# A change to a kernel

A Trainium2 kernel in raw Bass. Each change is traced through the code before it is run; then its result is given, and at the end why.

## The inputs

From the reference program:

~~~python
D_MODEL = 1024
BATCH = 1
SEQ = 256
DEPTH = 2
HEAD_DIM_ATTN = 64
N_HEADS_SB = 8
N_HEADS_DIL = 8
WIDTH_SB = N_HEADS_SB * HEAD_DIM_ATTN
WIDTH_DIL = N_HEADS_DIL * HEAD_DIM_ATTN
ATTN_WIDTH = WIDTH_SB + WIDTH_DIL
DIL_CONFIGS = ((128, 1), (512, 4), (2048, 16))
Q_BLOCK = 128
NUM_BUCKETS = 32
MAX_DISTANCE = 2048
N_HEADS_MLSTM = 8
HEAD_DIM_MLSTM = D_MODEL // N_HEADS_MLSTM
MLSTM_WIDTH = N_HEADS_MLSTM * HEAD_DIM_MLSTM
MLSTM_CHUNK = 128
CONV_WIDTH = 4
FORGET_BIAS_LO = 3.0
FORGET_BIAS_HI = 6.0
D_FF = 2816
N_EVEN = (DEPTH + 1) // 2
N_ODD = DEPTH // 2
EPS = 1e-6
N_EVEN_2 = (DEPTH + 1) // 2
N_ODD_2 = DEPTH // 2
HEAD_DIM = 64
NEG = -1e30
BIG = 1e30
NORM_EPS = 1e-6
N_BUCKETS = 32
MAX_DISTANCE_2 = 1024
N_BIAS_HEADS = 8
NSA_HEADS = 8
NSA_KV_HEADS = 2
NSA_GROUP = NSA_HEADS // NSA_KV_HEADS
CMP_LEN = 32
CMP_STRIDE = 16
CMP_HIDDEN = 256
SLC_BLOCK = 64
SLC_TOPN = 16
NSA_WINDOW = 512
NSA_QBLOCK = 128
MOBA_HEADS = 8
MOBA_BLOCK = 256
MOBA_TOPK = 3
MLA_HEADS = 4
def setup_inputs(seed=0):
    out = dict(first_inputs(seed))
    for name, value in second_inputs(seed + 1).items():
        if name != "x":
            out[name + "_2"] = value
    return out
def setup_inputs(seed=0):
    import zlib
    import numpy as np
    out = dict(_drawn_inputs(seed))
    spreads = {}
    factors = {'mlstm_head_g': 3.473,
     'rel_table_2': 3.129,
     'final_norm_2': 8.362,
     'norm_mix_2': 8.0,
     'norm_ffn_2': 3.498,
     'nsa_pos_k_2': 8.0,
     'nsa_pos_v_2': 8.0,
     'nsa_ck_w1_2': 4.53,
     'nsa_ck_w2_2': 5.074,
     'mla_q_norm_2': 8.0,
     'mla_kv_norm_2': 8.0,
     'mla_w_q_up_2': 3.111,
     'swa_sinks_2': 46.57}
    for name, (base, spread) in spreads.items():
        noise = np.random.default_rng([zlib.crc32(name.encode()), seed]).standard_normal(out[name].shape)
        drawn = base * np.exp(spread * noise) if base else spread * noise
        out[name] = jnp.asarray(drawn.astype(out[name].dtype))
    for name, factor in factors.items():
        out[name] = (out[name] * factor).astype(out[name].dtype)
    return out
~~~

## The kernel

This version passes the check below. Parts that the changes do not touch are left out, as marked.

~~~python
import math
from contextlib import ExitStack
import numpy as np
import concourse.bass as bass
from concourse import mybir
F32 = mybir.dt.float32
F32R = mybir.dt.float32r
ALU = mybir.AluOpType
ACT = mybir.ActivationFunctionType
AX = mybir.AxisListType
P = 128
T = 256
TT = T // P
D = 1024
KT = D // P
# ... lines 16 to 23 left out
NCMP = 15
# ... lines 25 to 28 left out
GAINBUFS = 4
# ... lines 30 to 41 left out
C_IDENT = 0
# ... lines 43 to 46 left out
C_AFTER = C_CAUSAL + W3
C_ONES = C_AFTER + P
# ... lines 49 to 51 left out
C_EPS = C_LOWER + 16
# ... lines 53 to 56 left out
NCONST = C_BLOCK + H
# ... lines 58 to 62 left out
    for at, mask in ((C_STICK, np.where(j > p, 0, NEG)), (C_MINCL, j >= p)):
# ... lines 64 to 98 left out
def build(nc, I, out):
    ctx = ExitStack()
    with ctx:
        def sb(name, shape, dt=F32):
            return ctx.enter_context(nc.sbuf_tensor(name, shape, dt))
        def sem(name):
            return ctx.enter_context(nc.semaphore(name))
# ... lines 106 to 112 left out
        nrm = sb("nrm", [P, TT, D])
        xh = sb("xh", [P, KT, T], F32R)
        xl = sb("xl", [P, KT, T], F32R)
        const = sb("const", [P, NCONST])
        gain = [sb(f"gain{i}", [P, D]) for i in range(GAINBUFS)]
# ... lines 118 to 135 left out
        stat = sb("stat", [P, 8])
        order = sb("group_order", [P, 4], mybir.dt.int32)
        psum = ctx.enter_context(nc.psum_tensor("psum", [P, 8, 512], F32))
# ... lines 139 to 159 left out
        dve_step = sem("dve_step")
        const_in = sem("const_in")
        x_in = sem("x_in")
        gain_in = [sem(f"gain{i}_in") for i in range(GAINBUFS)]
        gain_used = sem("gain_used")
# ... lines 165 to 174 left out
        spread_pe = sem("vectors_spread")
        squared = sem("squared")
        turned = sem("turned")
        turn_high = sem("turn_high")
        turn_low = sem("turn_low")
# ... lines 180 to 186 left out
        p_turned = sem("p_turned")
        p_read_act, p_read_dve = sem("p_read_act"), sem("p_read_dve")
        zeroed = sem("keys_padded")
        headout = sem("headout")
        out_done = sem("out_done")
        x_added = sem("x_added")
        tile_done = sem("token_tile_done")
        scaled = sem("outputs_scaled")
        normed = sem("normed")
        gate_copied = sem("gate_copied")
        def trio(name):
            return sem(name + "_pe"), sem(name + "_act"), sem(name + "_dve")
        setup_pe, setup_act, setup_dve = trio("setup")
        pad_dve, pad_act = sem("padding_dve"), sem("padding_act")
        stick_pe, stick_act, stick_dve = trio("stick")
        gates_pe, gates_act, gates_dve = trio("gates")
        ml_pe, ml_act, ml_dve = trio("mlstm")
        comp_pe, comp_act, comp_dve = trio("compress")
        cmp_pe, cmp_act, cmp_dve = trio("cmp")
        lat_pe, lat_act, lat_dve = trio("latent")
        route_pe, route_act, route_dve = trio("router")
# ... lines 208 to 219 left out
        ident = const[:, C_IDENT:C_IDENT + P]
# ... lines 221 to 244 left out
        GU, DN, GUM = (KT, 256), (2, D), (KT // 2, FE)
# ... lines 246 to 298 left out
        M_PRE, M_V = 0, 4096
# ... lines 300 to 309 left out
        def t2(at, scale=1.0):
            return [("TT", 0, 256, big[:, at:at + 512], scale)]
        def zpad(tile, pairs, scale=1.0):
# ... lines 313 to 346 left out
        PROJ_AT, at = {}, 0
# ... lines 348 to 374 left out
        def soft(products, pair, v, heads, dv, dst, bias=True, scale=1.0, pad=None, gate=None, added=False):
            return dict(products=products, pair=pair, v=v, heads=heads, pairs=heads // 2, dv=dv, dst=dst, bias=bias,
                        scale=scale, pad=pad, gate=gate, added=added)
        SOFT = {
# ... lines 379 to 387 left out
            "mla": soft(mla_heads, next_to, lambda h, t: vmla[:, t, h, P:2 * P], MH, P, 0, bias=False,
                        scale=192.0 ** -0.5),
# ... lines 390 to 394 left out
        at, steps = 0, 0
# ... lines 396 to 404 left out
        STAGES = []
# ... lines 406 to 413 left out
        for layer in range(2):
# ... lines 415 to 422 left out
            if layer == 0:
# ... lines 424 to 426 left out
                mixer_end(I["attn_w_out"][0], ("residual", "norm", 1.0))
            else:
                w = I["mlstm_w_in"][0]
                add("project", "mlstm", pieces=[("one", cols(w, 4 * D, 16), (KT, 16))] + linear_slots(w, [256] * 16))
                add("mlstm", gains=1)
                mixer_end(I["mlstm_w_out"][0], ("residual", "norm", 1.0))
            add("norm", None, gains=1)
            add("turn")
            add("ffn", FC, pieces=[("ffn", (layer, 1), FC)])
            add("residual", "norm", 0.5, gains=1)
        for layer in range(2):
            add("norm", "ada", gains=3)
# ... lines 439 to 451 left out
            add("norm", "ada", gains=3)
            add("turn")
            add("router")
            add("moe", layer, pieces=[("moe", layer, None)])
            add("residual", "gate", None, gains=1)
        add("final", gains=1)
        SLOT_OF, PREVIOUS, USES = [], [], []
        for kind, _, more in stream:
            slots = RING + 1 if kind == "moe" else RING
            for _ in range(6 * E if kind == "moe" else 3 * more if kind == "ffn" else 1):
# ... lines 462 to 467 left out
        for name, _, _ in STAGES:
            INSTANCE.append(seen.get(name, 0))
            seen[name] = INSTANCE[-1] + 1
        GAINS = []
        for layer in range(2):
            g = [I["norm_g"][layer, j] for j in range(6)]
            GAINS += g[0:3] + ([I["mlstm_head_g"][0]] if layer == 1 else []) + g[3:6]
        for layer in range(2):
            for name, m in (("norm_mix_2", 0), ("norm_ffn_2", 3)):
# ... lines 477 to 482 stand in the diff
        ADA_PIECES = {1: (0,), 2: (1, 2), 3: (3,), 4: (4, 5), 5: (6,), 6: (7, 8), 7: (9,), 8: (10, 11)}
        ADA_TURNS = {0: [(0, 0)], 1: [(0, 3)], 2: [(1, 0)], 3: [(1, 3)]}
        JOINED = [s > 0 and (name, STAGES[s - 1][0]) in (("norm", "residual"), ("final", "residual"),
                                                         ("turn", "norm"), ("ffn", "turn"), ("project", "turn"), ("moe", "router"), ("router", "turn"),
                                                         ("latent", "project"),
                                                         ("ffn", "setup"),
                                                         ("residual", "ffn"), ("residual", "outproj"),
                                                         ("residual", "moe"))
                  for s, (name, _, _) in enumerate(STAGES)] + [False]
        CROSSED = [3 * (s - sum(JOINED[1:s + 1])) for s in range(len(STAGES) + 1)]
# ... lines 493 to 497 left out
        def ran(s, *names):
            return sum(n in names for n, _, _ in STAGES[:s])
        block = ctx.enter_context(nc.Block())
        @block.sync
        def _(sp):
            def load(n, src, shape):
                if USES[n] > 1:
                    sp.wait_ge(piece_used, PREVIOUS[n] + 1)
                sp.dma_start(slot(n, shape), src).then_inc(loaded[SLOT_OF[n]], 16)
# ... lines 507 to 518 left out
            sp.dma_start(const[:, :], I["const"]).then_inc(const_in, 16)
# ... lines 520 to 532 left out
                        load(n + m, moe_piece(which, what, half, group[q % 4] * 4 + q // 4),
                             DN if which == "d" else GUM)
                    n += 6 * E
        @block.gpsimd
        def _(pool):
            def load_gain(k):
                if k >= GAINBUFS:
# ... lines 540 to 546 stand in the diff
                               bass.AP(rowbuf.tensor, at, [[W3 - 1, P], [P * W3, H], [1, T]])).then_inc(bias_in, 16)
                pool.dma_start(biasT[:, :, 0:P],
                               bass.AP(rowbuf.tensor, at + P, [[W3 - 1, P], [P * W3, H], [1, P]])).then_inc(bias_in, 16)
            def pad_keys(tile):
                tile = tile.rearrange("p (n h t) -> p n h t", h=2, t=T)
                for half in range(2):
                    pool.memset(tile[64 * half:64 * half + 64, :, 1 - half, :], 0.0).then_inc(zeroed, 1)
            def small_in(dst, src):
                pool.dma_start(dst, src).then_inc(extra_in, 16)
            def row(ap):
                return ap.rearrange("(a n) -> a n", a=1)
            def adaln(layer, first):
                w = I["ada_w_2"][layer].rearrange("(k p) (s r n) -> s r p k n", p=P, r=4, n=256)
                bias = I["ada_b_2"][layer:layer + 1, :].rearrange("a (s n) -> s a n", s=6)
# ... lines 561 to 564 left out
                def load_ada_bias(turn):
                    pool.dma_start(ada_bias, bias[first + turn]).then_inc(ada_bias_in, 16)
# ... lines 567 to 603 left out
            for s, (name, args, used) in enumerate(STAGES):
# ... lines 605 to 612 left out
                if name == "project" and args[0] != "attn":
                    pool.wait_ge(turn_low, 4 * ran(s, "turn"))
# ... lines 615 to 655 left out
        SQ0, n_sq = [], 0
        for name, args, _ in STAGES:
# ... lines 658 to 664 left out
        SPREAD0 = [sum(a[0] in ("ada", "gate") for n, a, _ in STAGES[:s] if n in ("norm", "residual"))
# ... lines 666 to 684 left out
        def wait_tile(eng, s, t):
            if t == 0:
                eng.wait_ge(tile_done, ran(s, "residual") + 1)
            elif STAGES[s - 1][0] == "moe":
                eng.wait_ge(returned, WINDOWS * ran(s, "moe"))
# ... lines 690 to 694 left out
        GAIN0 = [sum(u for _, _, u in STAGES[:s]) for s in range(len(STAGES))]
# ... lines 696 to 698 left out
        def wait_gain(eng, g):
            eng.wait_ge(gain_in[g % GAINBUFS], 16 * (g // GAINBUFS + 1))
# ... lines 701 to 749 left out
        def _(pe):
            def mm(out_, lhsT, rhs, start, stop, **kw):
                return pe.matmul(out_, lhsT, rhs, start=start, stop=stop, **kw)
            def piece_in(n):
                pe.wait_ge(loaded[SLOT_OF[n]], slot_count(n))
            def used(last, n):
                last.then_inc(piece_used, 1)
                pe.wait_ge(piece_used, n + 1)
                pe.nop().then_inc(split, 1)
# ... lines 759 to 767 left out
            xs = (xh, xl)
            def x_half(s, half):
                pe.wait_ge(turn_low, 4 * (ran(s, "turn") - 1) + 3 + half)
            def setup(s, k):
                pe.wait_ge(extra_in, EXTRA["setup"])
                pe.transpose(psum[:, 0, 0:8], aux[0:8, 16:144], ident[0:8, 0:8])
# ... lines 774 to 776 left out
            def turn_pads():
                pe.wait_ge(setup_dve, 3)
                for i in range(2):
                    for t in range(TT):
                        lo, at = 383 - P * t, 32 * i + 8 * t
                        pe.transpose(psum[:, 4, at:at + 8], pad_m[i][:, lo + 1:lo + 1 + P], ident[0:8, 0:8])
                        last = pe.transpose(psum[:, 4, at + 16:at + 24], pad_b[i][:, lo:lo + P], ident[0:8, 0:8])
                last.then_inc(setup_pe, 1)
            def flip_pads():
                pe.wait_ge(setup_dve, 4)
                mm(psum[:, 5, 0:64], const[:, C_FLIP:C_FLIP + P], small[:, S_PAD:S_PAD + 64], True, True)\
                    .then_inc(setup_pe, 1)
            def turn(s, k):
                for q in range(4):
                    t, half = q // 2, q % 2
                    if JOINED[s] and half == 0:
                        pe.wait_ge(normed, 2 * ran(s, "norm") - 2 + t + 1)
                    if q == 2 and STAGES[s + 1][0] == "router":
# ... lines 795 to 801 stand in the diff
                for kt in range(KT):
                    if kt % 4 == 0:
                        pe.wait_ge(turn_low, 4 * turn_ + 2 * t + kt // 4 + 1)
                    last = three(psum[0:E, 0, tokens], both((rw_high, rw_low), slice(0, P), slice(E * kt, E * kt + E)),
                                 both(xs, slice(0, P), kt, tokens), kt == 0, kt == KT - 1)
                return last
            def ffn(s, k, chunks):
# ... lines 809 to 811 left out
                def gate_up_products(c):
                    if c >= 2:
                        pe.wait_ge(hidden, h0 + steps * (c - 1))
                    for which, bank in (("g", GB + c % 2), ("u", UB + c % 2)):
# ... lines 816 to 818 left out
                        for f in range(2):
                            for kt in range(KT):
                                if c == 0 and which == "g" and f == 0 and kt % 4 == 0:
                                    x_half(s, kt // 4)
                                last = three(psum[:, bank, f * T:(f + 1) * T],
                                             both(w, slice(0, P), kt, slice(f * P, (f + 1) * P)),
                                             both(xs, slice(0, P), kt, slice(0, T)), kt == 0, kt == KT - 1)
                        last.then_inc(piece_used, 1)
                def down_products(c):
# ... lines 828 to 831 left out
                    def product(f, t, half):
                        return three(psum[:, 2 * t + half, :],
                                     both(h, slice(0, P), f, slice(t * P, (t + 1) * P)),
                                     both(w, slice(0, P), f, slice(half * 512, (half + 1) * 512)),
# ... lines 836 to 988 left out
            def turn_gates():
                pe.wait_ge(extra_in, EXTRA["mlstm"])
                pe.wait_ge(proj_read, PROJ_AT["mlstm"] + 1)
                pe.transpose(psum[:, 4, 0:64], aux[0:64, 16:144], ident[0:64, 0:64])
                for t in range(TT):
                    for i in range(2):
                        at = S_MG + 16 * t + 8 * i
                        last = pe.transpose(psum[0:8, 5 + i, t * P:(t + 1) * P], small[:, at:at + 8], ident)
                last.then_inc(gates_pe, 1)
            def gate_columns():
                pe.wait_ge(gates_act, 2)
                for t in range(TT):
                    pe.transpose(psum[:, 7, 8 * t:8 * t + 8], aux[0:8, A_G + t * P:A_G + (t + 1) * P], ident[0:8, 0:8])
                    last = pe.transpose(psum[:, 7, 16 + 8 * t:24 + 8 * t],
                                        aux[0:8, A_F + t * P:A_F + (t + 1) * P], ident[0:8, 0:8])
                last.then_inc(gates_pe, 1)
            def mlstm(s, k):
                def products(h):
                    if h >= 2:
                        pe.wait_ge(ml_dve, 4 * (h - 1))
                    mm(psum[:, h % 2, 0:T], spread(ident[0:8, h], 1, P), aux[0:8, A_L:A_L + T], True, True)\
# ... lines 1010 to 1022 left out
                for h in range(H):
                    if h + 1 < H:
                        products(h + 1)
                    values(h)
            def spread_vector(g, bank):
                wait_gain(pe, g)
                for half in range(2):
# ... lines 1030 to 1041 stand in the diff
                if k == 0:
                    turn_pads()
                if kind == "gate":
                    spread_vector(GAIN0[s], 4).then_inc(spread_pe, 1)
            def turn_positions():
                pe.wait_ge(extra_in, EXTRA["even"])
                pe.transpose(psum[:, 7, 0:32], aux[0:32, 0:P], ident[0:32, 0:32])
                pe.transpose(psum[:, 7, 32:64], aux[0:32, P:2 * P], ident[0:32, 0:32]).then_inc(comp_pe, 1)
            def hidden_blocks(s, part):
# ... lines 1051 to 1055 left out
                for kt in range(KT):
                    j = half * KT + kt
                    last = mm(psum[0:30, 7, 256 * i:256 * i + 256], blocksF[i][:, j, :, :], w[:, kt, :], j == 0, j == 15)
                used(last, n)
            def compressed(s, i):
                if i < 2:
                    hidden_blocks(s, 2 + i)
                if i == 3:
                    pe.wait_ge(comp_act, 1)
                    for part in range(4):
                        at = N_U + P * part
                        last = pe.transpose(psum[:, 7, part * 30:(part + 1) * 30], big[0:30, at:at + P],
                                            ident[0:30, 0:30])
# ... lines 1069 to 1089 left out
                if i == 7:
                    pe.wait_ge(cmp_act, 1)
                    for t in range(TT):
                        last = pe.transpose(psum[:, 7, t * P:(t + 1) * P], cS[:, t].rearrange("p h n -> p (h n)"), ident)
# ... lines 1094 to 1098 left out
            def latent(s, k):
# ... lines 1100 to 1125 left out
                pe.nop().then_inc(piece_used, 2)
                pe.nop().then_inc(split, 2)
# ... lines 1128 to 1136 left out
            def router(s, k):
                route_products(ran(s, "turn") - 1, 1).then_inc(route_pe, 1)
# ... lines 1139 to 1153 left out
            def gather(k, part):
                _, first, width, banks, per = gather_parts(part)
# ... lines 1156 to 1323 left out
            fns = {"setup": setup, "turn": turn, "ffn": ffn, "moe": moe, "project": project, "outproj": outproj,
                   "stick": stick, "soft": soft_attention, "mlstm": mlstm, "norm": norm,
                   "residual": residual, "latent": latent, "router": router}
            pe.wait_ge(const_in, 16)
            for s, (name, args, _) in enumerate(STAGES):
# ... lines 1329 to 1332 left out
        def _(act):
            steps = [0]
            def link(ins):
                steps[0] += 1
                ins.then_inc(act_step, 1)
                act.wait_ge(act_step, steps[0])
            def high_part(n, shape):
# ... lines 1340 to 1343 left out
                act.activation(wh[n % PARTS][:, 0:w], ring[SLOT_OF[n]][:, 0:w], ACT.Copy).then_inc(high, 1)
            def root_mean(ss, n, halved=False):
                scale, bias = (4.0 / n, C_EPS4) if halved else (1.0 / n, C_EPS)
                return act.activation(ss, ss, ACT.Sqrt, scale=scale, bias=const[:, bias:bias + 1])
# ... lines 1348 to 1354 left out
                act.activation(wide_at(PAD_AE, 2048), wide_at(PAD_AE, 2048), ACT.Exp).then_inc(setup_act, 1)
            def norm(s, k, m):
                if s == 0:
                    act.wait_ge(x_in, 16)
                for t in range(TT):
                    if JOINED[s]:
# ... lines 1361 to 1367 stand in the diff
                    act.activation(xh[:, f:f + 4, (q // 2) * P:(q // 2 + 1) * P],
                                   psum[:, q, :].rearrange("p (a b) -> p a b", a=4), ACT.Copy).then_inc(turn_high, 1)
                    if STAGES[s + 1][0] == "router" and q % 2:
                        token_rows(s, q // 2)
            def token_rows(s, t):
                if t == 1:
                    link(act.activation(stat[:, 7:8], const[:, C_EPS:C_EPS + 1], ACT.Sigmoid))
                act.wait_ge(normed, 2 * ran(s, "norm") - 2 + t + 1)
                act.activation(rows_h[:, t, :].rearrange("p (k q) -> p k q", k=KT),
                               nrm[:, t, :].rearrange("p (q k) -> p k q", k=KT), ACT.Copy).then_inc(rows_high, 1)
# ... lines 1378 to 1401 left out
            def scale_ada(q0, j):
                act.wait_ge(ada_in[j % 2], 32 * q0 + 16 * (j // 2 + 1))
                piece = ada_w[j % 2]
                for kk in range(KT):
                    ins = act.activation(piece[:, kk, :], piece[:, kk, :], ACT.Copy, scale=ccol[:, kk:kk + 1])
# ... lines 1407 to 1410 left out
            def moe(s, k, layer):
# ... lines 1412 to 1416 left out
                def gather_copies(part):
                    (hi, _), _, width, banks, per = gather_parts(part)
# ... lines 1419 to 1433 left out
                def hidden_high(q):
                    for w in windows_of(q):
# ... lines 1436 to 1438 left out
                        act.activation(hh[w == 1][:, :, :].rearrange("p f t -> p (f t)"), psum[:, UA[w == 1], :],
                                       ACT.Copy).then_inc(moe_high, 1)
# ... lines 1441 to 1445 left out
                def outputs_high(w):
# ... lines 1447 to 1449 left out
                    act.activation(y_h[w % 2], y_sum[w], ACT.Copy).then_inc(y_high, 1)
# ... lines 1451 to 1473 left out
                for side in range(2):
                    at = slice(256 * side, 256 * side + 256)
                    act.wait_ge(half_added, 2 * k + side + 1)
                    act.activation(y_h[0][:, at], y_sum[WINDOWS - 1][:, at], ACT.Copy).then_inc(half_high, 1)
            def project(s, k, name):
                widths = WIDTHS[name]
                act.wait_ge(ada_out, 16 * {"attn": 3, "mlstm": 9}.get(name, 12))
                for j, pieces in enumerate(PROJ[name]):
# ... lines 1482 to 1485 left out
                    for kind, c, m, dst, scale in pieces:
                        if kind == "N":
                            src = psum[:, b, at:at + TT * m].rearrange("p (t w) -> p t w", t=TT)
                            at += TT * m
                        elif kind == "V":
                            src = psum[:, b, 0:512].rearrange("p (t h w) -> p t h w", t=TT, h=2)
                        elif kind == "TT":
                            src = psum[:, b, 0:512]
                        elif kind == "T":
                            src = psum[0:m, b, at:at + T]
                            at += T
                        elif kind == "Z":
                            n = m // P
                            both_ = dst.rearrange("p (j h t) -> p j h t", j=n, h=2)
                            src = psum[:, b, at:at + n * T].rearrange("p (j t) -> p j t", j=n)
                            act.activation(both_[0:64, :, 0, :], src[0:64], ACT.Copy, scale=scale)
                            dst, src = both_[64:P, :, 1, :], src[64:P]
                            at += n * T
                        else:
                            dst = dst.rearrange("p (i o t) -> p i o t", i=2, o=2)
                            src = psum[64:P, b, :].rearrange("p (i t) -> p i t", i=2)
                            act.activation(dst[:, :, 1, :], src, ACT.Copy, scale=scale)
                            dst, src = dst[:, :, 0, :], psum[0:64, b, :].rearrange("p (i t) -> p i t", i=2)
# ... lines 1509 to 1517 left out
            def latent_roots():
# ... lines 1519 to 1526 left out
                root_mean(stat[:, 2:4], P).then_inc(lat_act, 1)
            def gates(j):
                l, f = aux[0:8, A_L:A_L + T], aux[0:8, A_F:A_F + T]
                if j == 3:
# ... lines 1531 to 1533 left out
                    act.activation(l, l, ACT.Ln, bias=ones[0:8, :]).then_inc(gates_act, 1)
                if j == 5:
                    act.wait_ge(gates_dve, 8)
                    act.activation(f, f, ACT.Exp, scale=-1.0).then_inc(gates_act, 1)
# ... lines 1538 to 1546 left out
            def residual(s, k, kind, coef):
                if kind == "norm":
                    for t in range(TT):
                        wait_tile(act, s, t)
                        act.activation(sq[:, :], psum[:, 2 * t:2 * t + 2, :].rearrange("p b w -> p (b w)"),
                                       ACT.Square, accum_out=stat[:, t:t + 1]).then_inc(summed, 1)
                        act.wait_ge(summed, 2 * NORMED[s] + t + 1)
                        root_mean(stat[:, t:t + 1], D, halved=coef == 0.5).then_inc(squared, 1)
                else:
                    act.wait_ge(spread_pe, SPREAD0[s] + 1)
                    act.activation(gain[GAIN0[s] % GAINBUFS][:, :], psum[:, 4:6, :].rearrange("p b w -> p (b w)"),
                                   ACT.Copy).then_inc(gate_copied, 1)
            def stick(s, k):
# ... lines 1560 to 1564 left out
                for p in range(H // 2):
                    sp = wide[:, 1, 2 * p:2 * p + 2, :]
                    act.activation(sp, sp, ACT.Ln, bias=ones).then_inc(stick_act, 1)
# ... lines 1568 to 1573 left out
            def soft_attention(s, k, names):
                run = pairs_of(names)
                for i, (name, p) in enumerate(run):
# ... lines 1577 to 1587 left out
                    act.activation(PT[0][:, :], psum[:, 2, 0:W3], ACT.Copy).then_inc(p_read_act, 1)
# ... lines 1589 to 1601 left out
            def mlstm(s, k):
# ... lines 1603 to 1611 left out
                for h in range(H):
                    act.wait_ge(ml_dve, 4 * h + 2)
                    act.activation(mE[h % 2], mE[h % 2], ACT.Exp, scale=-1.0).then_inc(ml_act, 1)
# ... lines 1615 to 1623 left out
                act.activation(den, den, ACT.Sqrt, scale=1.0 / P).then_inc(ml_act, 1)
# ... lines 1625 to 1632 left out
            def router(s, k):
# ... lines 1634 to 1636 left out
            def final(s, k):
# ... lines 1638 to 1643 left out
            for s, (name, args, _) in enumerate(STAGES):
                if name in fns:
                    fns[name](s, INSTANCE[s], *args)
                if name in ("ffn", "moe", "outproj"):
                    act.activation(stat[:, 7:8], const[:, C_EPS:C_EPS + 1], ACT.Sqrt)
                boundary(act, s + 1)
            act.dma_start(out.rearrange("(t p) d -> p t d", p=P), nrm[:, :, :]).then_inc(out_done, 16)
            act.wait_ge(out_done, 16)
        @block.vector
        def _(dve):
            steps = [0]
            def link(ins):
                steps[0] += 1
                ins.then_inc(dve_step, 1)
                dve.wait_ge(dve_step, steps[0])
            def mark(ins, signal, value):
                ins.then_inc(signal, 1)
                dve.wait_ge(signal, value)
            def tt(out_, a, b, op):
                return dve.tensor_tensor(out_, a, b, op)
            def setup(s, k):
# ... lines 1665 to 1670 left out
                tt(rw_low[:, :], small[:, S_RW:S_RW + P], rw_high[:, :].bitcast(F32), ALU.subtract)
# ... lines 1672 to 1684 left out
                for i in range(2):
                    tt(pad_a[i], pad_m[i][:, 0:512], pad_m[i][:, 1:513], ALU.subtract)
                    ins = tt(pad_e[i], pad_b[i], pad_m[i][:, 1:513], ALU.subtract)
# ... lines 1688 to 1693 left out
            def copy_pads():
                dve.wait_ge(setup_pe, 2)
                mark(dve.tensor_copy(small[:, S_PAD:S_PAD + 64], psum[:, 4, 0:64]), setup_dve, 4)
            def place_pads():
                dve.wait_ge(setup_pe, 3)
                link(dve.tensor_copy(small[:, S_PAD:S_PAD + 64], psum[:, 5, 0:64]))
# ... lines 1700 to 1706 stand in the diff
                for t in range(TT):
                    if m is None:
                        if JOINED[s]:
                            dve.wait_ge(x_added, 2 * ran(s, "residual") - 2 + t + 1)
                        tt(nrm[:, t, :], x[:, t, :], gain[g % GAINBUFS][:, :], ALU.mult)
                    dve.wait_ge(squared, SQ0[s] + t + 1)
                    link(dve.reciprocal(stat[:, t:t + 1], stat[:, t:t + 1]))
                    if m is None:
                        ins = dve.tensor_scalar(nrm[:, t, :], nrm[:, t, :], stat[:, t:t + 1], None, ALU.mult)
                    else:
                        ins = dve.scalar_tensor_tensor(out=nrm[:, t, :], in0=x[:, t, :], scalar=stat[:, t:t + 1],
                                                       in1=gain[g % GAINBUFS][:, :], op0=ALU.mult, op1=ALU.mult)
                    done = 2 * (ran(s, "norm", "final")) + t + 1
                    if m is None:
                        mark(ins, normed, done)
                    else:
                        link(ins)
                        dve.wait_ge(spread_pe, SPREAD0[s] + 1)
                        link(dve.scalar_tensor_tensor(out=nrm[:, t, :], in0=scale, scalar=1.0,
                                                      in1=nrm[:, t, :], op0=ALU.add, op1=ALU.mult))
                        mark(tt(nrm[:, t, :], nrm[:, t, :], shift, ALU.add), normed, done)
                for _ in range(1 if m is None else 3):
                    dve.nop().then_inc(gain_used, 1)
# ... lines 1730 to 1735 stand in the diff
                    dve.wait_ge(turn_high, 4 * k + q + 1)
                    tt(xl[place], psum[:, q, :].rearrange("p (a b) -> p a b", a=4), xh[place].bitcast(F32),
                       ALU.subtract).then_inc(turn_low, 1)
            def low_part(s, n, shape):
                dve.wait_ge(high, SPLIT0[s] + n - PIECE0[s] + 1 - unsplit_until(n))
                w = shape[0] * shape[1]
                tt(low[SLOT_OF[n]][:, 0:w], ring[SLOT_OF[n]][:, 0:w], wh[n % PARTS][:, 0:w].bitcast(F32), ALU.subtract)\
# ... lines 1743 to 1750 left out
            def project(s, k, name):
                widths = WIDTHS[name]
                for j in range(lows_ready(s), len(widths)):
                    low_part(s, PIECE0[s] + j, (KT, widths[j]))
# ... lines 1755 to 1758 left out
            def ffn(s, k, chunks):
# ... lines 1760 to 1762 left out
                def hidden_features(c):
# ... lines 1764 to 1773 left out
                    tt(hl[c % 2][:, :, :], h, hh[c % 2][:, :, :].bitcast(F32), ALU.subtract).then_inc(hidden, 1)
                def low_of(which, c):
                    low_part(s, chunk_piece(n0, which, c, chunks), DN if which == "d" else GU)
                for c in range(chunks):
                    if c + 1 < chunks:
                        low_of("g", c + 1)
                        low_of("u", c + 1)
                    hidden_features(c)
                    low_of("d", c)
# ... lines 1783 to 1785 left out
            def moe(s, k, layer):
# ... lines 1787 to 1789 left out
                def low_of(m):
                    if m < len(order_) and not unsplit(order_[m][2]):
                        low_part(s, n0 + m, DN if order_[m][1] == "d" else GUM)
                def gather_rests(part):
                    (hi, lo), _, width, banks, per = gather_parts(part)
                    for j, bank in enumerate(banks):
                        dve.wait_ge(gather_high, gather_count(k, part, j))
                        to = slice(per * j, per * (j + 1))
                        tt(lo[:, to, :], psum[:, bank, :].rearrange("p (k t) -> p k t", k=per),
                           hi[:, to, :].bitcast(F32), ALU.subtract).then_inc(gather_low, 1)
# ... lines 1800 to 1811 left out
                def hidden_low(q):
                    for w in windows_of(q):
# ... lines 1814 to 1820 left out
                        tt(lo, psum[:, UA[w == 1], :], hi.bitcast(F32), ALU.subtract).then_inc(moe_low, 1)
# ... lines 1822 to 1832 left out
                def outputs_low(w):
                    dve.wait_ge(y_high, (WINDOWS - 1) * k + w + 1)
                    tt(y_l[w % 2], y_sum[w], y_h[w % 2].bitcast(F32), ALU.subtract).then_inc(y_low, 1)
# ... lines 1836 to 1871 left out
            def residual(s, k, kind, coef):
# ... lines 1873 to 1878 left out
                for t in range(TT):
# ... lines 1880 to 1890 left out
                    if kind == "norm":
                        dve.wait_ge(squared, SQ0[s] + t + 1)
                        link(dve.reciprocal(stat[:, t:t + 1], stat[:, t:t + 1]))
                        ins = dve.scalar_tensor_tensor(out=x[:, t, :], in0=nrm[:, t, :], scalar=stat[:, t:t + 1],
# ... lines 1895 to 1900 left out
            def stick(s, k):
                for p in range(H // 2):
                    dve.wait_ge(stick_pe, p + 1)
                    for lo, hi, bank in ((0, T, p % 2), (T, W3, 6 + p % 2)):
                        tt(wide[:, 0, 2 * p:2 * p + 2, lo:hi],
                           psum[:, bank, 0:2 * (hi - lo)].rearrange("p (h w) -> p h w", h=2),
                           spread(const[:, C_STICK + lo:C_STICK + hi], 1, 2), ALU.add).then_inc(stick_dve, 1)
# ... lines 1908 to 1916 left out
            def biased_scores(name, p):
# ... lines 1918 to 1926 left out
                for t, lo, hi, bank in tiles:
                    add = biasT[:, hs, lo:hi] if a["bias"] else spread(const[:, C_CAUSAL + lo:C_CAUSAL + hi], 1, 2)
                    dve.scalar_tensor_tensor(out=wide[:, 0, hs, lo:hi],
                                             in0=psum[:, bank, 0:2 * (hi - lo)].rearrange("p (h w) -> p h w", h=2),
                                             scalar=a["scale"], in1=add, op0=ALU.mult, op1=ALU.add).then_inc(biased, 1)
# ... lines 1932 to 1935 left out
                if a["pad"] is not None:
# ... lines 1937 to 1939 left out
                    if p == a["pairs"] - 1:
                        dve.wait_ge(biased, at + 5)
                        tmp = small[:, S_R:S_R + 16].rearrange("p (h t) -> p h t", t=TT)
                        tt(tmp, nmx, m, ALU.subtract).then_inc(pad_dve, 1)
# ... lines 1944 to 2021 left out
            def convolve(c):
                dve.wait_ge(proj_read, PROJ_AT["mlstm"] + c + 1)
                for step, tap in enumerate((1, 2, 3, 0)):
                    for i, acc in enumerate(conv_sum):
                        m, n = 2 * (c - 1) + i, 8 + 8 * (c - 1) + 2 * step + i
                        w = small[:, S_CONVW + 16 * (3 - tap) + m:S_CONVW + 16 * (3 - tap) + m + 1]
                        src = big_t(M_PRE, m)
# ... lines 2029 to 2031 left out
                        elif tap:
                            ins = dve.scalar_tensor_tensor(out=acc[:, tap:T], in0=src[:, 0:T - tap], scalar=w,
                                                           in1=acc[:, tap:T], op0=ALU.mult, op1=ALU.add)
                        else:
                            ins = dve.scalar_tensor_tensor(out=src, in0=src, scalar=w, in1=acc, op0=ALU.mult,
                                                           op1=ALU.add)
                        ins.then_inc(gates_dve, 1)
            def mlstm(s, k):
                scale = 1.0 / math.sqrt(P)
# ... lines 2041 to 2091 left out
            def blocks(i):
                at = (N_KC, N_VC)[i]
                for v in range(2):
                    for odd in range(2):
                        p0 = 64 * v
                        part = big[p0:p0 + 64, at + odd:at + odd + 1]
                        tokens = bass.AP(part.tensor, part.offset, [list(part.ap[0]), [2, 16], [16, NCMP]])
# ... lines 2099 to 2101 left out
            def compressed(i):
# ... lines 2103 to 2110 left out
                if i == 4:
# ... lines 2112 to 2115 left out
                    tt(vblock.rearrange("p (h w) -> p h w", h=H), spread(psum[:, 7, 64:128], 1, H),
                       spread(const[:, C_BLOCK:C_BLOCK + H], 2, 64), ALU.mult).then_inc(comp_dve, 1)
                if i == 5:
# ... lines 2119 to 2129 left out
                    tt(cS, cS, spread(mx, 3, 16), ALU.subtract).then_inc(cmp_dve, 1)
# ... lines 2131 to 2162 left out
            def latent_columns_turned():
# ... lines 2164 to 2166 left out
                for t in range(TT):
# ... lines 2168 to 2170 left out
                    ins = dve.scalar_tensor_tensor(out=ckv, in0=ckv, scalar=stat[:, 2 + t:3 + t], in1=aux[:, 256:384],
# ... lines 2172 to 2194 left out
            def router(s, k):
# ... lines 2196 to 2272 left out
            def final(s, k):
# ... lines 2274 to 2289 left out
def kernel(**inputs):
# ... lines 2291 to 2295 left out
    I = {name: nc.dram_tensor(f"in_{name}", a.shape, F32, kind="ExternalInput").ap() for name, a in arrays.items()}
# ... lines 2297 to 2300 left out
~~~

## The check

Each version is built for the chip and then run in the instruction-level simulator with its race detector on. The run must end, and the outputs must be finite and agree with the reference within bounds. A version can fail by a data race, a semaphore race, a deadlock, NaN or inf, wrong values, a read of memory that it has not written, or a refusal by the build. The simulator fills memory that was never written with NaN and refuses most reads of bytes that still belong to an earlier tile.

## Change 1, to the kernel above

~~~diff
--- before.py
+++ after.py
@@ -477,6 +477,9 @@
                 GAINS += [I[name][layer]] + [modpart[layer, v] for v in (m + 1, m, m + 2)]
         GAINS.append(I["final_norm_2"])
         assert len(GAINS) == sum(s[2] for s in STAGES)
+        def by_columns(s):
+            return STAGES[s][0] == "norm" and STAGES[s + 2][0] != "router"
+        COLUMNS = {sum(u for _, _, u in STAGES[:s]) for s in range(len(STAGES)) if by_columns(s)}
         ada_w = [big[:, SLOT * i:SLOT * (i + 1)].rearrange("p (k n) -> p k n", k=KT) for i in range(2)]
         ada_sum = [big[:, 2 * SLOT + D * i:2 * SLOT + D * (i + 1)] for i in range(2)]
         ada_bias = aux[0:1, 0:D]
@@ -540,7 +543,12 @@
                     pool.wait_ge(gain_used, k - GAINBUFS + 1)
                 src = GAINS[k] if len(GAINS[k].shape) == 2 else GAINS[k].rearrange("(a n) -> a n", a=1)\
                     .broadcast_to([P, D])
-                pool.dma_start(gain[k % GAINBUFS][:, :], src).then_inc(gain_in[k % GAINBUFS], 16)
+                if k in COLUMNS:
+                    pool.dma_start(gain[k % GAINBUFS][:, 0:KT], GAINS[k].rearrange("(k p) -> p k", p=P),
+                                   allow_slow_non_contiguous=True)\
+                        .then_inc(gain_in[k % GAINBUFS], 16)
+                else:
+                    pool.dma_start(gain[k % GAINBUFS][:, :], src).then_inc(gain_in[k % GAINBUFS], 16)
             def load_bias(kind):
                 at = rowbuf[kind].offset + 127
                 pool.dma_start(biasT[:, :, P:W3],
@@ -795,7 +803,10 @@
                         route_products(k, 0)
                     for i in range(4):
                         f = (4 * half + i) * P
-                        last = pe.transpose(psum[:, q, i * P:(i + 1) * P], nrm[:, t, f:f + P], ident)
+                        if s and by_columns(s - 1):
+                            last = mm(psum[:, q, i * P:(i + 1) * P], x[:, t, f:f + P], nrm[:, t, 0:P], True, True)
+                        else:
+                            last = pe.transpose(psum[:, q, i * P:(i + 1) * P], nrm[:, t, f:f + P], ident)
                     last.then_inc(turned, 1)
             def route_products(turn_, t):
                 tokens = slice(t * P, (t + 1) * P)
@@ -1030,12 +1041,22 @@
                     last = mm(psum[:, bank + half, :], const[:, C_ONES:C_ONES + P],
                               gain[g % GAINBUFS][:, half * 512:(half + 1) * 512], True, True)
                 return last
+            def column_vector(g, at):
+                wait_gain(pe, g)
+                for f in range(KT):
+                    last = mm(psum[:, 4, at + f:at + f + 1], gain[g % GAINBUFS][:, f * P:(f + 1) * P],
+                              const[:, C_ONES:C_ONES + 1], True, True)
+                return last
             def norm(s, k, m):
                 if m is not None:
                     if k_gate(s):
                         pe.wait_ge(gate_copied, k_gate(s))
-                    spread_vector(GAIN0[s] + 1, 4)
-                    spread_vector(GAIN0[s] + 2, 6).then_inc(spread_pe, 1)
+                    if by_columns(s):
+                        column_vector(GAIN0[s] + 1, 0)
+                        column_vector(GAIN0[s] + 2, KT).then_inc(spread_pe, 1)
+                    else:
+                        spread_vector(GAIN0[s] + 1, 4)
+                        spread_vector(GAIN0[s] + 2, 6).then_inc(spread_pe, 1)
                 elif k == 1:
                     flip_pads()
             def residual(s, k, kind, coef):
@@ -1361,7 +1382,26 @@
                         act.wait_ge(x_added, 2 * ran(s, "residual") - 2 + t + 1)
                     link(act.activation(sq[:, :], x[:, t, :], ACT.Square, accum_out=stat[:, t:t + 1]))
                     root_mean(stat[:, t:t + 1], D).then_inc(squared, 1)
+            def turn_columns(s, k):
+                g = GAIN0[s - 1]
+                cols_ = gain[g % GAINBUFS]
+                wait_gain(act, g)
+                for q in range(4):
+                    tokens = slice((q // 2) * P, (q // 2 + 1) * P)
+                    act.wait_ge(turned, 4 * k + q + 1)
+                    for i in range(4):
+                        f = 4 * (q % 2) + i
+                        if STAGES[s - 1][1][0] is None:
+                            ins = act.activation(xh[:, f, tokens], psum[:, q, i * P:(i + 1) * P], ACT.Copy,
+                                                 scale=cols_[:, f:f + 1])
+                        else:
+                            ins = act.activation(xh[:, f, tokens], psum[:, q, i * P:(i + 1) * P], ACT.Identity,
+                                                 scale=cols_[:, KT + f:KT + f + 1],
+                                                 bias=cols_[:, 2 * KT + f:2 * KT + f + 1])
+                    ins.then_inc(turn_high, 1)
             def turn(s, k):
+                if by_columns(s - 1):
+                    return turn_columns(s, k)
                 for q in range(4):
                     f = 4 * (q % 2)
                     act.wait_ge(turned, 4 * k + q + 1)
@@ -1700,7 +1740,56 @@
                 for i in range(2):
                     m = small[:, S_PAD + 32 * i:S_PAD + 32 * i + 16]
                     dve.tensor_scalar(m, m, -1.0, None, ALU.mult)
+            def norm_columns(s, k, m):
+                g = GAIN0[s]
+                cols_ = gain[g % GAINBUFS]
+                wait_gain(dve, g)
+                if m is not None:
+                    dve.wait_ge(spread_pe, SPREAD0[s] + 1)
+                    dve.scalar_tensor_tensor(out=cols_[:, KT:2 * KT], in0=psum[:, 4, 0:KT], scalar=1.0,
+                                             in1=cols_[:, 0:KT], op0=ALU.add, op1=ALU.mult)
+                    link(dve.tensor_copy(cols_[:, 2 * KT:3 * KT], psum[:, 4, KT:2 * KT]))
+                for t in range(TT):
+                    dve.wait_ge(squared, SQ0[s] + t + 1)
+                    link(dve.reciprocal(stat[:, t:t + 1], stat[:, t:t + 1]))
+                    mark(dve.tensor_scalar(nrm[:, t, 0:P], ident, stat[:, t:t + 1], None, ALU.mult),
+                         normed, 2 * ran(s, "norm", "final") + t + 1)
+                if k == 1:
+                    place_pads()
+            def turn_columns(s, k):
+                g = GAIN0[s - 1]
+                cols_ = gain[g % GAINBUFS]
+                for q in range(4):
+                    t = q // 2
+                    tokens = slice(t * P, (t + 1) * P)
+                    if STAGES[s - 1][1][0] is None:
+                        dve.wait_ge(turn_high, 4 * k + q + 1)
+                        for i in range(4):
+                            f = 4 * (q % 2) + i
+                            ins = dve.scalar_tensor_tensor(out=xl[:, f, tokens], in0=psum[:, q, i * P:(i + 1) * P],
+                                                           scalar=cols_[:, f:f + 1],
+                                                           in1=xh[:, f, tokens].bitcast(F32),
+                                                           op0=ALU.mult, op1=ALU.subtract)
+                    else:
+                        whole = nrm[:, t, 512:1024]
+                        dve.wait_ge(turned, 4 * k + q + 1)
+                        for i in range(4):
+                            f = 4 * (q % 2) + i
+                            ins = dve.tensor_scalar(whole[:, i * P:(i + 1) * P], psum[:, q, i * P:(i + 1) * P],
+                                                    cols_[:, KT + f:KT + f + 1],
+                                                    cols_[:, 2 * KT + f:2 * KT + f + 1], ALU.mult, ALU.add)
+                        link(ins)
+                        dve.wait_ge(turn_high, 4 * k + q + 1)
+                        f = 4 * (q % 2)
+                        ins = tt(xl[:, f:f + 4, tokens], whole.rearrange("p (a b) -> p a b", a=4),
+                                 xh[:, f:f + 4, tokens].bitcast(F32), ALU.subtract)
+                    ins.then_inc(turn_low, 1)
+                dve.wait_ge(turn_low, 4 * k + 4)
+                for _ in range(STAGES[s - 1][2]):
+                    dve.nop().then_inc(gain_used, 1)
             def norm(s, k, m):
+                if by_columns(s):
+                    return norm_columns(s, k, m)
                 g = GAIN0[s]
                 wait_gain(dve, g)
                 scale, shift = (psum[:, b:b + 2, :].rearrange("p b w -> p (b w)") for b in (4, 6))
@@ -1730,6 +1819,8 @@
                 if k == 1:
                     place_pads()
             def turn(s, k):
+                if by_columns(s - 1):
+                    return turn_columns(s, k)
                 for q in range(4):
                     f = 4 * (q % 2)
                     place = (slice(0, P), slice(f, f + 4), slice((q // 2) * P, (q // 2 + 1) * P))
~~~

### Trace

1. Hunks in the diff's order.
 - `by_columns` is added. `COLUMNS` is the set of first gain indices of the norms whose turn is not followed by a router.
 - Pool: for k in `COLUMNS`, only `gain[k % 4][:, 0:8]` is filled, with the same +16.
 - PE turn: `mm(psum[:, q, ...], x, nrm[:, t, 0:P])` replaces the transpose, in banks 0 to 3.
 - PE norm: `column_vector` writes bank 4, columns 0 to 15, in place of banks 4 to 7. `spread_pe` still gets one increment.
 - ACT: `turn_columns` writes `xh` with scale and bias from `cols_`.
 - DVE: `norm_columns` writes gain columns 8 to 23 and a diagonal in `nrm[:, t, 0:128]`. `turn_columns` writes `xl`, uses `nrm[:, t, 512:1024]` and increments `turn_low` and `gain_used`. Dispatch lines are added to norm and turn.

2. Indices. Each printed norm is followed by turn and then a consumer, so `STAGES[s + 2]` exists. `add("norm", None, gains=1)` makes `args[0]` None, matching `fns[name](s, INSTANCE[s], *args)`, and `[1][0]` reads the same value. The ada norm takes three gains: the vector, `m + 1`, `m`. Column 0 of `COLUMNS` is the vector, of length 1024, and `"(k p) -> p k"` places feature k*128+p at partition p, column k. The partition is dim 0 of the destination. The layout agrees.

3. The product. `mm` computes lhsT.T @ rhs, with lhsT = x[token, feature] and rhs = diag(stat)[token, token]. Element (feature, token) is x[token, feature]*stat[token], which is the normalised transpose. For q = 0, i = 0 it fills psum[:, 0, 0:128] from features 0:128; for q = 3, i = 3, bank 3, 384:512 from features 896:1024. Every `mm` has start=True; it clears bits and not data, as the Trainium skill's PSUM page says, and nothing accumulates across the four. The values stand.

4. Who orders PE's new read of `x`? ACT waits for `x_in` at s = 0, or for `x_added` when joined, then squares and increments `squared`. DVE waits for `squared` and marks `normed` at 2*(norms before)+t+1. PE waits for `normed` at 2*ran(s, "norm")-2+t+1. For the first norm these are 1 and 2 on both sides. The chain covers both token tiles, since PE's wait is at half 0 of each.

5. Is `nrm[:, t, 0:P]` overwritten while a residual still needs it? The residual computes x from nrm on DVE. ACT waits for `x_added` before `squared`, and DVE waits for that. The earlier use has completed.

6. Column vectors. modpart supplies [P, D] partials, formerly summed by the ones matrix. `column_vector` uses gain[:, f*128:...] as lhsT and one column of ones, so out[m] is the sum over partitions of feature f*128+m. With at = 0 and at = 8 they fill columns 0..7 and 8..15. DVE waits for `spread_pe`, then computes (psum+1)*gain into 8..15 of the gain buffer and copies the shift to 16..23. The 24 columns are all written before use: 0:8 by the DMA under `wait_gain`, the rest before `normed`. `link` on the copy precedes the next consumers. Bank 4 was the first target of the old code too, under the same `gate_copied` wait, and PE writes no further bank until `normed`, except `flip_pads` in bank 5, which belongs to a None norm. No conflict there.

7. ACT's read of `cols_`. In the ada case ACT waits for `turned`, which PE increments after `normed`, which follows the `link`ed writes. In the None case ACT has its own `wait_gain`. ACT.Copy with a pointer scale already occurs in `scale_ada`; Identity with scale and bias is func(scale*in+bias). The two DVE pointer scalars are both fp32. At most one tensor input comes from PSUM in each DVE instruction. Legal.

8. Can Pool reload a buffer under a reader? The nops for `gain_used` moved to the end of the turn. DVE waits for `turn_high` at 4k+4 before its last subtraction, then for `turn_low` 4k+4, so ACT and DVE have finished with `cols_`. PE's reads of g+1 and g+2 ended before `spread_pe`. The count is `STAGES[s - 1][2]`, 3 or 1, equal to the old count, so Pool's thresholds stay aligned. A later release could stall Pool for one stage longer. Norm and turn need only their own gains, at most 3 of 4 buffers, and the turn waits for nothing further from Pool. Pool's loading lines are left out, but no cycle shows in print.

9. `turn_columns` on DVE, None case: q = 0 waits for `turn_high` 1, computes psum*scale - xh, and increments `turn_low` once per q. That is 4 per turn, as `x_half` and `route_products` expect.

10. Ada case: `whole` for q = 0 and q = 1 is the same half of nrm. The q = 1 writes follow q = 0's reads on one strictly ordered engine. The read after write within q is closed by `link(ins)`, whose increment belongs to the last of four in-order instructions. PE reads columns 0:128 of nrm meanwhile, which are disjoint. ACT rounds one fused multiply-add and DVE may round twice; the low part is taken from DVE's value, so xh + xl stays near fp32.

11. Does the ada turn have two engines on one bank? ACT's Identity and DVE's tensor_scalar both wait only for `turned` 4k+q+1 and both read bank q. The old turn had DVE wait for `turn_high` first. The Trainium skill's PSUM page counts ScalarE read against VectorE read on one bank and quadrant as a collision. These are reads of the same finished data, so no memory ordering fault follows. Whether the simulator's detector reports read against read is not settled by the printed code. The residual's ACT Square and DVE product over banks 2t, 2t+1 may already overlap, but those DVE lines (1873 to 1890) are left out. This stays open as a hardware hazard.

12. Another reader of a full `nrm`, `token_rows`, runs only before a router, where the old path remains. `place_pads` is kept at k == 1 in `norm_columns`, after `flip_pads` on PE as before.

13. Weighing. Values, counts and gain lifetimes close. The riskiest new access is the pair of reads of bank q in the ada turn, ordered only after PE by `turned`; against the writer both are covered by that line, and against each other by nothing. If the detector flags reads, the failure is a bank conflict. Otherwise the version is expected to pass, with `link(ins)` and `wait_ge(turn_low, 4 * k + 4)` closing the remaining hazards.

Verdict before the run: it passes the check (chance of passing: 73 in 100).

### Result

The version failed with a data race.

~~~text
PsumBankConflict: PSUM bank conflict (core 0): Activation READ(psum) and the earlier DVE READ(psum) both use PSUM bank 0, partitions 0-31, and nothing orders them: the earlier instruction is DVE instruction #664 and engine Activation is only synchronized with DVE instructions through #658.
Prior Instruction I-19451 : DVE TensorScalarPtr out=[dt.float32@nrm_set+896:[[2048, 128], [1, 128]]] in=[dt.float32@psum_set+384:[[4096, 128], [1, 128]], dt.float32@gain1_set+11:[[1024, 128], [1, 1]], dt.float32@gain1_set+19:[[1024, 128], [1, 1]]] op0=AluOpType.mult reverse0=False op1=AluOpType.add reverse1=False apply_transpose=False is_tensor_scalar_addr=False is_scalar_tensor_tensor=False is_tensor_tensor_scan=False negate_second_output=False  update:S[dve_step]++1
Current Instruction I-16891 : ACT Activation wait:S[turned]>=33 out=[dt.float32r@xh_set:[[2048, 128], [1, 128]]] in=[dt.float32@psum_set:[[4096, 128], [1, 128]], dt.float32@gain1_set+16:[[1024, 128], [1, 1]], dt.float32@gain1_set+8:[[1024, 128], [1, 1]], 0] func=ActivationFunctionType.Identity 
~~~

## Trying a fix

Step 11 found it: Activation's `turned` >= 33 is k = 8, q = 0, and DVE #664 is i = 3 there (`psum_set+384`, gain1 columns 11 and 19). Both read bank 0. DVE must wait for `turn_high` before its four reads, as the None branch does.

~~~diff
--- before.py
+++ after.py
@@ -1773,5 +1773,5 @@
                     else:
                         whole = nrm[:, t, 512:1024]
-                        dve.wait_ge(turned, 4 * k + q + 1)
+                        dve.wait_ge(turn_high, 4 * k + q + 1)
                         for i in range(4):
                             f = 4 * (q % 2) + i
@@ -1780,5 +1780,4 @@
                                                     cols_[:, 2 * KT + f:2 * KT + f + 1], ALU.mult, ALU.add)
                         link(ins)
-                        dve.wait_ge(turn_high, 4 * k + q + 1)
                         f = 4 * (q % 2)
                         ins = tt(xl[:, f:f + 4, tokens], whole.rearrange("p (a b) -> p a b", a=4),
~~~

ACT increments `turn_high` on its fourth read of bank q, after its own wait for `turned`, so the moved wait orders DVE behind both PE and ACT. ACT may go on to bank q + 1, which DVE is not reading. ACT waits for nothing from DVE inside the turn, so no cycle arises, and no count changes. The remaining risk is a later fault in the ada stages, which the first run never reached. Chance of passing: 83 in 100.

The patched version failed with a data race.

~~~text
RaceCondition: Single-core race (core 0)
WRITE(nrm) without proper synchronization with prior op READ(nrm) which is DVE instruction #665, but this WRITE is only synchronized with DVE instructions through #664.
Prior Instruction I-19453 : DVE TensorTensor wait:S[dve_step]>=49 out=[dt.float32r@xl_set:[[2048, 128], [256, 4], [1, 128]]] in=[dt.float32@nrm_set+512:[[2048, 128], [1, 512]], dt.float32@xh_set:[[2048, 128], [256, 4], [1, 128]]] op=AluOpType.subtract  update:S[turn_low]++1
[cut]
~~~

### A second try, on top of the first

The bank conflict is gone; a second fault that it hid now shows. The earlier DVE #665 is q = 0's subtraction: it reads `nrm_set+512`, 512 wide, after `dve_step` >= 49, the `link` on #664. The message is cut before the writer's line. By the code the next writer is q = 1's first `tensor_scalar`, since t = q // 2 gives both the same `whole`. DVE has waited only through #664, and `turn_high` comes from ACT, which never waits for #665. Step 10's claim that engine order suffices was wrong; the reused `whole` set the fault off. DVE must wait for #665's own `turn_low` increment before the rewrite. `mark` with 4 * k + q + 1 supplies that for q = 0 and q = 2, and at q = 3 it equals the old closing wait, which it replaces.

~~~diff
--- before.py
+++ after.py
@@ -1783,6 +1783,5 @@
                         ins = tt(xl[:, f:f + 4, tokens], whole.rearrange("p (a b) -> p a b", a=4),
                                  xh[:, f:f + 4, tokens].bitcast(F32), ALU.subtract)
-                    ins.then_inc(turn_low, 1)
-                dve.wait_ge(turn_low, 4 * k + 4)
+                    mark(ins, turn_low, 4 * k + q + 1)
                 for _ in range(STAGES[s - 1][2]):
                     dve.nop().then_inc(gain_used, 1)
~~~

Each subtraction is now complete before DVE starts the next q, so both rewrites of `whole`, at q = 1 and q = 3, follow the reads. `turn_low` still gets four increments per turn, all from DVE, and the last wait is for 4k + 4 before the `gain_used` nops. The wait needs only DVE's own instruction, so it cannot deadlock. The later ada stages remain unproved, with their gain reloads and numerical bounds the main risks. Chance of passing: 82 in 100.

The patched version passed the check.

The pass confirms that moving the `turn_high` wait ends the bank conflict and that `mark` ends the race on `nrm`; the patched version was not run on a chip. The patch cures both faults but orders more than needed: only q = 1 and q = 3 rewrite `whole`, yet `mark` also waits after q = 1 and, in the None branch, after q = 0, q = 1 and q = 2; the wait at q = 3 stood there before. It gives up ACT and DVE reading one bank together.

## Why change 1 failed

The bank rule decides the first fault: a read by ScalarE and a read by VectorE of one bank and quadrant need an order. On a chip, the Trainium skill's PSUM page measured such pairs raising `PSUM_COLLISION`, status 1004, mostly with wrong data. Before the change DVE read each bank after `turn_high`.

The second rule is the detector's: a VectorE write over bytes that an earlier VectorE instruction read needs a wait or an explicit drain that covers that read's completion. On DVE the old turn wrote no scratch. VectorE's queue is strict FIFO and no run was made on a chip, so this second fault, and the cure by `mark`, are shown only against the detector.

The trace in hindsight. Step 11 reached the pair, both waits and the page's rule, then wrote "no memory ordering fault follows" and left the matter to the detector. Finished data does not settle it, since the rule includes reads against reads. It also noted that the old turn "had DVE wait for `turn_high` first", the order that the change removed and the patched version restores. Its remark on the residual, a possible overlap resting on left-out lines, softened the finding.

Step 10 saw that q = 0 and q = 1 share `whole` and closed the hazard with "one strictly ordered engine". The queue is in order, but the second run showed that the detector does not take this as enough.

Step 13 then credits `link(ins)` and `wait_ge(turn_low, 4 * k + 4)` with closing the remaining hazards. The first stands before the subtraction and the second after all four passes, so neither orders that subtraction before the next rewrite. Step 13 ranked the pair of reads as the riskiest and saw it ordered "by nothing", yet forecast a pass; that finding should have made the verdict a failure.

To carry over. When a change lets ScalarE and VectorE both start on one producer's signal, check each shared PSUM bank and quadrant for an order between the two engines, even if both only read. When it reuses scratch within a loop, look for a wait that covers the last read before each rewrite, even on one engine.
